# A change to a kernel

A Trainium2 kernel in raw Bass. Each change is traced through the code before it is run; then its result is given, and at the end why.

## The inputs

From the reference program:

~~~python
D_MODEL = 1024
BATCH = 1
SEQ = 512
DEPTH = 2
DA_HEADS = 8
DA_HEAD_DIM = 64
DA_WIDTH = DA_HEADS * 2 * DA_HEAD_DIM
SSD_WIDTH = D_MODEL
SSD_HEAD_DIM = 64
SSD_HEADS = SSD_WIDTH // SSD_HEAD_DIM
SSD_GROUPS = 2
SSD_STATE = 128
SSD_CONV = 4
SSD_CHUNK = 128
SSD_CONV_DIM = SSD_WIDTH + 2 * SSD_GROUPS * SSD_STATE
SW_HEADS = 16
SW_KV_HEADS = 2
SW_GQ = SW_HEADS // SW_KV_HEADS
SW_HEAD_DIM = 64
SW_WIDTH = SW_HEADS * SW_HEAD_DIM
SW_KV_WIDTH = SW_KV_HEADS * SW_HEAD_DIM
WINDOW = 128
Q_BLOCK = 128
EPS = 1e-5
N_EVEN = (DEPTH + 1) // 2
N_ODD = DEPTH // 2
EVEN_IN = 4 * DA_WIDTH + SSD_WIDTH + SSD_CONV_DIM + SSD_HEADS
EVEN_SPLITS = [DA_WIDTH, 2 * DA_WIDTH, 3 * DA_WIDTH, 4 * DA_WIDTH,
               4 * DA_WIDTH + SSD_WIDTH, 4 * DA_WIDTH + SSD_WIDTH + SSD_CONV_DIM]
ODD_IN = 2 * SW_WIDTH + 2 * SW_KV_WIDTH
ODD_SPLITS = [SW_WIDTH, SW_WIDTH + SW_KV_WIDTH, SW_WIDTH + 2 * SW_KV_WIDTH]
DEPTH_2 = 1
HEAD_DIM = 64
SB_HEADS = 4
DSA_HEADS = 4
NSA_HEADS = 4
def setup_inputs(seed=0):
    out = dict(first_inputs(seed))
    for name, value in second_inputs(seed + 1).items():
        if name != "x":
            out[name + "_2"] = value
    return out
def setup_inputs(seed=0):
    import zlib
    import numpy as np
    out = dict(_drawn_inputs(seed))
    spreads = {}
    factors = {'conv_b_a': 2.788,
     'ssd_norm_a': 3.955,
     'lambda_q1_a': 8.0,
     'lambda_k1_a': 8.0,
     'lambda_k2_a': 2.8,
     'subln_a': 6.812,
     'norm_c': 7.126,
     'b_in_c': 4.336,
     'cmp_pos_k_2': 8.0,
     'cmp_pos_v_2': 3.475,
     'norm_mem_q_2': 8.0,
     'norm_mem_kv_2': 6.816,
     'sinks_c': 4.913,
     'norm_ffn_2': 8.0}
    for name, (base, spread) in spreads.items():
        noise = np.random.default_rng([zlib.crc32(name.encode()), seed]).standard_normal(out[name].shape)
        drawn = base * np.exp(spread * noise) if base else spread * noise
        out[name] = __import__('jax').numpy.asarray(drawn.astype(out[name].dtype))
    for name, factor in factors.items():
        out[name] = (out[name] * factor).astype(out[name].dtype)
    return out
~~~

## The kernel

This version passes the check below. Parts that the changes do not touch are left out, as marked.

~~~python
import math
from contextlib import ExitStack
import concourse.bass as bass
import numpy as np
from concourse import mybir
F32 = mybir.dt.float32
F32R = mybir.dt.float32r
ALU = mybir.AluOpType
ACT = mybir.ActivationFunctionType
AXX = mybir.AxisListType.X
P = 128
D = 1024
S = 512
NT = S // P
# ... lines 15 to 23 left out
NFF = FF // P
N_CMP = 31
EPS_A = 1e-5
# ... lines 27 to 62 left out
def build(nc, w_dram, x_dram, mem_dram, const_dram, cols_dram, rows_dram, big_dram, out_dram):
    ctx = ExitStack()
    with ctx:
# ... lines 66 to 96 left out
        ps = ctx.enter_context(nc.psum_tensor("ps", [P, 8, 512], F32))
# ... lines 98 to 126 left out
        ss = small[:, 0:64]
        ms = small[:, 64:128]
# ... lines 129 to 140 left out
        def stream(sp, n_cut):
            end = min(cut_before[0] + n_cut + RAW, N_UNITS)
            for u in range(issued[0], end):
                if u >= RAW:
                    sp.wait_ge(lo_ready, u - RAW + 1)
                sp.dma_start(raw[:, u % RAW, :], w_dram[u]).then_inc(raw_loaded[u % RAW], 16)
            issued[0] = max(issued[0], end)
# ... lines 148 to 168 left out
                def _(sp):
                    for s in old_sems:
                        sp.sem_clear(s)
                    for p in parts:
                        p.sync(sp)
                    stream(sp, n_cut)
                    for p in parts:
                        p.store(sp)
                @block.tensor
                def _(pe):
                    for p in parts:
                        for _ in p.pe(pe) or ():
                            pass
                @block.scalar
                def _(act):
                    for p in parts:
                        for _ in p.act(act) or ():
                            pass
                @block.vector
                def _(dve):
                    for p in parts:
                        for _ in p.dve(dve) or ():
                            pass
                @block.gpsimd
                def _(pool):
                    for p in parts:
                        p.pool(pool)
            end_stage(n_cut)
        def end_stage(n_cut):
            cut_before[0] += n_cut
            first_unit[0] = cut_before[0] - 1
            for s in old_sems:
                nc.release_semaphore(s)
            old_sems.clear()
        class Part:
            cuts = 0
            def sync(self, sp):
                pass
            def store(self, sp):
                pass
            def pe(self, pe):
                pass
            def act(self, act):
                pass
            def dve(self, dve):
                pass
            def pool(self, pool):
                pass
# ... lines 217 to 220 left out
        tables_loaded = sem("tables_loaded")
# ... lines 222 to 224 left out
        class Setup(Part):
            def sync(self, sp):
                for t in range(NT):
                    sp.dma_start(x[:, t, :], x_dram[t * P:(t + 1) * P, :]).then_inc(x_tile[t], 16)
            def act(self, act):
                act.dma_start(consts[:, 0:P], const_dram[:, 0:P]).then_inc(const_loaded, 16)
                act.dma_start(cols[:, :], cols_dram).then_inc(small_loaded, 16)
                act.dma_start(rows[:, :], rows_dram.partition_broadcast(P)).then_inc(small_loaded, 16)
            def pe(self, pe):
                pe.wait_ge(const_loaded, 16)
            def dve(self, dve):
                dve.memset(neg_half, -0.5).then_inc(setup_chain, 1)
            def pool(self, pool):
                pool.wait_ge(setup_chain, 1)
        class Lambda(Part):
            def act(self, act):
                act.wait_ge(lam_dots, 2)
                act.activation(small[:, 334:336], small[:, 332:334], ACT.Exp).then_inc(lam_exps, 1)
                act.activation(small[:, 336:352], row("a_log"), ACT.Exp).then_inc(lam_exps, 1)
                act.wait_ge(tables_loaded, 16)
            def dve(self, dve):
# ... lines 246 to 256 left out
                   .then_inc(setup_chain, 1)
# ... lines 258 to 263 stand in the diff
                    sem(tag + n) for n in ("_squared", "_mean", "_rooted", "_scaled", "_turned", "_out_hi", "_out_lo"))
                self.src, self.nt, self.eps, self.gain, self.xs, self.ready = src, nt, eps, gain, xs, ready
                self.first, self.tables, self.after = first, tables, after
                self.n_tok = nt * P
                self.cuts = 0 if first is None else 1
                if after:
                    after.after = self
            def act(self, act):
                for t in range(self.nt):
                    if self.ready:
                        act.wait_ge(*self.ready(t))
                    act.activation(self.xs[:, t, :], self.src[:, t, :], ACT.Square, scale=D ** -0.5,
                                   accum_out=ss[:, t:t + 1])\
                       .then_inc(self.squared, 1)
                yield
                if self.tables:
                    act.dma_start(consts[:, P:], const_dram[:, P:]).then_inc(tables_loaded, 16)
# ... lines 281 to 287 left out
            def add_eps(self, dve, t):
                dve.wait_ge(self.squared, t + 1)
                dve.tensor_scalar(ms[:, t:t + 1], ss[:, t:t + 1], self.eps, None, ALU.add).then_inc(self.mean, 1)
# ... lines 291 to 294 left out
            def beside(self, dve, t, half):
# ... lines 296 to 317 left out
            def pool(self, pool):
                for t in range(self.nt):
                    pool.wait_ge(self.mean, t + 1)
                    pool.tensor_tensor(rs[:, t:t + 1], ms[:, t:t + 1], neg_half[:, 0:1], ALU.pow)\
                        .then_inc(self.rooted, 1)
# ... lines 323 to 331 left out
        class Projection(Part):
            def __init__(self, tag, stage, jobs, outs, nt=NT, banks=(0, 1, 2, 3, 4, 5, 6, 7), norm=None, low="dve", beside=None):
                self.done, self.out_act, self.out_dve = sem(tag + "_done"), sem(tag + "_out_act"), sem(tag + "_out_dve")
# ... lines 335 to 341 left out
                self.norm, self.low, self.beside = norm, low, beside
                self.widths, self.last_unit = [], []
                u = 0
                for job in jobs:
# ... lines 346 to 348 left out
                        self.last_unit.append(u - 1)
# ... lines 350 to 355 stand in the diff
                    who = self.outs[j][0]
                    n = sum(o[0] == who for o in self.outs[:j + 1])
                    pe.wait_ge(self.out_act if who == "act" else self.out_dve, n)
            def pe(self, pe):
                u, i, n_tok = self.u0, 0, self.nt * P
                for job in self.jobs:
                    if job[0] == "F":
                        self.emptied(pe, i)
                        w = unit(pe, u)
                        for k in range(KD):
                            if self.norm and i == 0:
                                pe.wait_ge(self.norm.out_lo, k + 1)
# ... lines 368 to 373 left out
                        z.then_inc(self.done, 1)
# ... lines 375 to 381 left out
                    for k in range(KD):
                        if k % bk == 0:
                            w = unit(pe, u)
                        for t in range(self.nt):
# ... lines 386 to 390 left out
                            if k == KD - 1:
                                z.then_inc(self.done, 1)
# ... lines 393 to 396 left out
            def act(self, act):
                for f in range(self.n + 1):
                    if f < self.n:
                        cut_high(act, self.u0 + f + 1)
                    for i, (who, what, dst, arg) in enumerate(self.outs):
                        if who != "act" or self.last_unit[i] != f - 1:
                            continue
                        act.wait_ge(self.done, i + 1)
# ... lines 405 to 442 left out
            def pool(self, pool):
                if self.low == "pool":
                    for f in range(1, self.n + 1):
                        cut_low(pool, self.u0 + f)
        class Combine(Part):
            def __init__(self, tag, stage, y, nk, x_back=0, before=None):
                self.done, self.out_dve = sem(tag + "_done"), sem(tag + "_out_dve")
                self.u0, self.y, self.nk, self.x_back, self.before = START[stage], y, nk, x_back, before
                self.cuts = nk - 1
                self.after = None
            def ready(self, t):
                return self.out_dve, 2 * t + 2
            def act(self, act):
                for k in range(1, self.nk):
                    cut_high(act, self.u0 + k)
# ... lines 458 to 493 left out
        class Turn(Part):
            def __init__(self, tag, src, dst, nk, gain=None, gate=None):
                self.turned, self.silued, self.gated, self.out_hi, self.out_lo = (
                    sem(tag + n) for n in ("_turned", "_silued", "_gated", "_out_hi", "_out_lo"))
                self.src, self.dst, self.nk, self.gate, self.silus_issued = src, dst, nk, gate, False
                self.gain = gain or (lambda k: 1.0)
            def pe(self, pe):
                for k in range(self.nk):
                    for t in range(NT):
                        last = pe.transpose(ps[:, k, t * P:(t + 1) * P], self.src(t, k), ident)
                    last.then_inc(self.turned, 1)
# ... lines 505 to 531 left out
            def pool(self, pool):
                for k in range(self.nk if self.gate else 0):
                    pool.wait_ge(self.out_hi, k + 1)
                    pool.tensor_tensor(self.dst(k)[1], self.gate(k), self.dst(k)[0].bitcast(F32),
                                       ALU.subtract).then_inc(self.out_lo, 1)
# ... lines 537 to 542 stand in the diff
            NS = 2
            NP = 4
            LAG = 3 if maps == 2 else 4
            NPT = LAG - 1
            fills = fill.n if fill else 0
            def first_turn(step):
                return min(step, n) * fill.pe_turns // n
# ... lines 550 to 559 left out
            scored, maxed, expd, mixed, turned, pT_out, valued, out_done, dve_chain, esunk, squared = (
                sem(tag + "_" + m) for m in names)
            def score(i, m):
                return ps[:, (i % NS) * maps + m, 0:units[i]["w"]]
            def prob(i, m):
                a = ((i % NP) * maps + m) * 512
                return scr[:, a:a + units[i]["w"]]
            def pT(i):
                a = (i % NPT) * 512
                return big_row[:, a:a + 512] if maps == 2 else scr[:, 2048 + a:2560 + a]
            def stat(first, i, m=None):
# ... lines 571 to 590 stand in the diff
                    for step in range(n + LAG):
                        if step < n:
                            i, u = step, units[step]
                            if i >= NS:
                                pe.wait_ge(expd if u["mask"] is None else maxed, i - NS + 1)
                            for m in range(maps):
# ... lines 597 to 600 left out
                        if 2 <= step < n + 2:
                            i, u = step - 2, units[step - 2]
                            pe.wait_ge(mixed if maps == 2 else expd, i + 1)
# ... lines 604 to 609 left out
                        if step >= LAG:
# ... lines 611 to 617 left out
                                                 u["v"][b], start=b == 0, stop=b == nb - 1)
# ... lines 619 to 626 stand in the diff
                    for step in range(n + (LAG + 2 if squares else 2)):
# ... lines 628 to 649 left out
                        if squares and step >= LAG + 2:
                            i, u = step - LAG - 2, units[step - LAG - 2]
                            act.wait_ge(out_done, i + 1)
                            if i:
                                act.wait_ge(squared, i)
                            act.activation(junk[:, :], u["out"], ACT.Square, accum_out=squares(i))\
# ... lines 656 to 663 stand in the diff
                    def beside_turns(step):
                        return (min(step + 1, n) * lead.turns // n - min(step, n) * lead.turns // n) if lead else 0
                    if lead:
                        next(beside)
# ... lines 668 to 716 left out
                    for _ in filler or ():
# ... lines 718 to 724 stand in the diff
            NP = min(4, (4096 - 2 * width) // (2 * width))
# ... lines 726 to 728 left out
            fills = fill.n if fill else 0
            def first_turn(step):
                return min(step, fill.span or n) * fill.pe_turns // (fill.span or n)
# ... lines 732 to 738 left out
                sem(tag + "_" + m) for m in names)
# ... lines 740 to 748 left out
            def stat(first, i, m=None):
# ... lines 750 to 769 stand in the diff
                    for step in range(n + LAG):
                        if step < n:
                            i, u = step, units[step]
                            if i >= NS:
                                pe.wait_ge(expd if u["mask"] is None else maxed, i - NS + 1)
# ... lines 775 to 809 left out
                        if joint:
                            for _ in range(pe_turns(step, 1)):
# ... lines 812 to 819 stand in the diff
                    for step in range(n + 2):
                        if rest and step in (3, 5):
                            rest.later_act(act, 11 + (step - 3) // 2)
                        for _ in range(turns(step)):
                            next(filler, None)
                        for g, heads_g in enumerate(groups):
# ... lines 826 to 838 left out
                            if step < n:
                                i, u = step, units[step]
                                act.wait_ge(maxed, i + 1)
                                for m in heads_g:
# ... lines 843 to 845 left out
                                    whole = u["mask"] is None
# ... lines 847 to 849 left out
                                if g == ng - 1:
# ... lines 851 to 858 stand in the diff
                    def beside_turns(step):
                        return lead.rounds(step + 1) - lead.rounds(step) if lead else 0
                    if lead:
                        next(beside)
# ... lines 863 to 866 left out
                    for step in range(n + LAG + 1):
# ... lines 868 to 902 left out
                        if rest and step == 3:
                            rest.later(dve, 11)
                        if fill and step == 0:
                            fill.prepare(dve)
                        for _ in range(turns(step)):
                            next(filler, None)
                        for _ in range(beside_turns(step)):
                            next(beside, None)
                    for _ in filler or ():
# ... lines 912 to 918 stand in the diff
        qT, kT, gT = part(Q, [8, S]), part(K, [8, S]), part(G, [8, S])
        v_tok, z_tok = part(V, [NT, D]), part(Z, [NT, D])
        xbc = part(XBC, [12, S])
        dt_T = small[:, 400:912]
        jobs = [("F",)] * 16 + [("T", 512, 2)] * 4 + [("F",)]
        outs = [("act" if j % 2 == 0 else "dve", "copy", qT[:, j, :], 0.125 * 2.0 ** (j + 1)) for j in range(8)]
        outs += [("act" if j % 2 == 0 else "dve", "copy", kT[:, j, :], 1.0) for j in range(8)]
        for tok, what in ((v_tok, "copy"), (z_tok, "silu")):
            for c in range(2):
                for t in range(NT):
                    who = "act" if what == "silu" or t % 2 == 0 else "dve"
# ... lines 930 to 936 stand in the diff
        fill_a = Projection("in_a2", "in_a2", [("F",)] * 12, outs, banks=(6, 7), low="pool")
        fill_g = Projection("in_a3", "in_a3", [("F",)] * 8, [("dve", "gate", gT[:, j, :], 1.0) for j in range(8)],
                            banks=(2, 3), low="pool")
        tanhed = sem("tanhed")
        units = []
        for h in range(DA_H):
            for t in range(NT):
                w = (t + 1) * P
                units.append(dict(q=[token(qT[m * 64:m * 64 + 64, h, :], t) for m in range(2)],
                                  k=[kT[m * 64:m * 64 + 64, h, 0:w] for m in range(2)], w=w,
# ... lines 947 to 953 stand in the diff
        sl_mean, sl_rooted, sl_scaled, silu_done = (
            sem(m) for m in ("sl_mean", "sl_rooted", "sl_scaled", "silu_done"))
# ... lines 956 to 958 left out
        class GateFill(Part):
            cuts = fill_g.n
# ... lines 961 to 965 left out
            def act_turn(self, act):
# ... lines 967 to 970 left out
                if j >= 0:
                    act.wait_ge(fill_g.done, j + 1)
                    act.activation(gate_a[:, j, :], fill_g.bank(j, S), ACT.Tanh, scale=0.5).then_inc(tanhed, 1)
            def dve_turn(self, dve, j):
                dve.wait_ge(tanhed, j + 1)
                dve.scalar_tensor_tensor(gate_a[:, j, :], gate_a[:, j, :], 1.0, fill_g.bank(j, S), ALU.add, ALU.mult)\
                   .then_inc(fill_g.out_dve, 1)
            started_pe, turns_act = False, 0
        gates = GateFill()
# ... lines 980 to 986 stand in the diff
            def act(self, act):
# ... lines 988 to 992 left out
                gates.act_turn(act)
                for j in range(12):
                    act.activation(xbc[:, j, :], xbc[:, j, :], ACT.Silu).then_inc(silu_done, 1)
            def pool(self, pool):
                pool.wait_ge(sl_mean, 1)
                for t in range(NT):
                    pool.tensor_tensor(rs[:, t * 8:t * 8 + 8], ms[:, t * 8:t * 8 + 8], neg_half[:, 0:8], ALU.pow)\
                        .then_inc(sl_rooted, 1)
                cut_low(pool, fill_g.u0 + 1)
            def scale(self, eng, t):
                eng.wait_ge(sl_rooted, t + 1)
                ya_t = heads_a[:, t * 8:t * 8 + 8, :]
                eng.tensor_tensor(ya_t, ya_t, rs[:, t * 8:t * 8 + 8].unsqueeze(2).broadcast_to([P, 8, P]),
# ... lines 1006 to 1019 stand in the diff
# ... lines 1020 to 1035 left out
        def times_dt(eng, t, done):
            eng.tensor_tensor(xdt[:, t, :].rearrange("p (h d) -> p h d", h=SSD_H),
                              xs_tok[:, t, :].rearrange("p (h d) -> p h d", h=SSD_H),
                              dtv[:, t * 16:(t + 1) * 16].unsqueeze(2).broadcast_to([P, SSD_H, SSD_P]),
                              ALU.mult).then_inc(done, 1)
# ... lines 1041 to 1120 left out
            def pool(self, pool):
                cut_low(pool, fill_g.u0 + 2)
                pool.wait_ge(xs_out_act, 4)
                pool.wait_ge(xs_out_dve, 4)
                times_dt(pool, NT - 1, xdt_pool)
                cut_low(pool, fill_g.u0 + 3)
# ... lines 1127 to 1425 left out
            def pool(self, pool):
                for k in range(8):
                    if k == 4:
                        pool.wait_ge(gs_mean, 1)
                        pool.tensor_tensor(rs[:, 0:8], ms[:, 0:8], neg_half[:, 0:8], ALU.pow).then_inc(gs_rooted, 1)
                    pool.wait_ge(self.ya_hi_out, k + 1)
                    pool.tensor_tensor(h_lo[:, k, :], gate_a[:, k, :], h_hi[:, k, :].bitcast(F32),
                                       ALU.subtract).then_inc(self.ya_lo_out, 1)
        out_a = OutA()
        norm_c = Norm("norm_c", x, NT, EPS_A, "norm_c", part(12288, [NT, D]), out_a.ready,
# ... lines 1436 to 1445 left out
        jobs = [("F",)] * 10
        outs = [("dve", "bias", k_once, (col("bk"), 1.0)), ("dve", "bias", v_once, (col("bv"), 1.0))]
# ... lines 1448 to 1450 left out
        queries_c = sem("queries_c")
        class Stacks:
# ... lines 1453 to 1455 left out
            def later_act(self, act, f):
                i = f - 2
                if i == 0 or 2 <= i < 10:
                    whole, _, hi = self.source(i)
                    act.wait_ge(in_c.out_dve, i + 1)
# ... lines 1461 to 1477 left out
            def later(self, dve, f):
                i = f - 2
                if i == 0 or 2 <= i < 10:
                    whole, lo, hi = self.source(i)
                    dve.wait_ge(c_hi, 2 if i == 0 else 2 * i)
                    for m, r in enumerate(HALVES):
                        dve.tensor_tensor(lo[r, :], whole[r, :], hi[r, m, :].bitcast(F32), ALU.subtract)\
                           .then_inc(c_lo, 1)
        stacks = Stacks()
        in_c = Projection("in_c", "in_c", jobs, outs, banks=(0, 1, 2, 3, 4, 5, 6), norm=norm_c, beside=stacks)
        class KeyCopies(Part):
            def act(self, act):
                act.wait_ge(values_turned, 1)
                act.activation(v_tok, ps[:, 7, :].rearrange("p (t d) -> p t d", t=NT), ACT.Copy)
            def pe(self, pe):
                pe.wait_ge(norm_c.out_lo, 8)
                pe.wait_ge(in_c.out_dve, 2)
                for t in range(NT):
# ... lines 1496 to 1503 stand in the diff
        units = []
        for h in range(0, SW_H, 2):
            kv = h // 8
            for t in range(NT):
                lo = max(t - 1, 0) * P
                w = (t + 1) * P - lo
                units.append(dict(q=[token(q_stack[:, h + m, :], t) for m in range(2)],
                                  halves=[half[:, kv, lo:lo + w] for half in (k_his, k_los)], w=w,
                                  ready=(queries_c, 32 * (h // 2 + 1)),
                                  mask=const("sw")[:, 2 * P - w:],
# ... lines 1514 to 1516 left out
# ... lines 1517 to 1523 stand in the diff
        out_c = Combine("out_c", "out_c", lambda k: (h_hi[:, k, :], h_lo[:, k, :]), 8, before=turn_c)
        class RowNorm(Part):
            def __init__(self, tag, eps, after, loads, store=False):
                self.squared, self.mean, self.rooted, self.scaled = (
                    sem(tag + m) for m in ("_squared", "_mean", "_rooted", "_scaled"))
                self.eps, self.storing, self.before, self.loads = eps, store, after, loads
                after.after = self
            def act(self, act):
                for t in range(NT):
                    act.wait_ge(*self.before.ready(t))
                    act.activation(scr[:, t * D:(t + 1) * D], x[:, t, :], ACT.Square, scale=D ** -0.5,
                                   accum_out=ss[:, 32 + t:33 + t])\
                       .then_inc(self.squared, 1)
            def pool(self, pool):
                for t in range(NT):
                    pool.wait_ge(self.mean, t + 1)
                    pool.tensor_tensor(rs[:, 32 + t:33 + t], ms[:, 32 + t:33 + t], neg_half[:, 0:1], ALU.pow)\
                        .then_inc(self.rooted, 1)
# ... lines 1542 to 1545 left out
            def add_eps(self, dve, t):
                dve.wait_ge(self.squared, t + 1)
                dve.tensor_scalar(ms[:, 32 + t:33 + t], ss[:, 32 + t:33 + t], self.eps, None, ALU.add)\
                   .then_inc(self.mean, 1)
            def beside(self, dve, t, half):
# ... lines 1551 to 1556 left out
            def dve(self, dve):
                self.add_eps(dve, NT - 1)
                self.scale(dve, NT - 1)
            def store(self, sp):
                if self.storing:
                    for t in range(NT):
                        sp.wait_ge(self.scaled, t + 1)
                        sp.dma_start(out_dram[t * P:(t + 1) * P, :], x[:, t, :]).then_inc(stored, 16)
                    sp.wait_ge(stored, 16 * NT)
        class TwoNorms(Norm):
            def __init__(self, tag, eps_x, eps, gain, xs, after, first):
                super().__init__(tag, x, NT, eps, gain, xs, after.ready, first=first, after=after)
                self.weighted, self.squared_x, self.eps_in, self.both, self.root_x, self.x_out = (
                    sem(tag + m) for m in ("_weighted", "_squared_x", "_eps_in", "_both", "_root_x", "_x_out"))
                self.eps_x = eps_x
# ... lines 1572 to 1590 left out
            def pool(self, pool):
                for t in range(NT):
                    pool.wait_ge(self.both, t + 1)
                    pool.tensor_tensor(rs[:, t:t + 1], ms[:, t:t + 1], neg_half[:, 0:1], ALU.pow)\
                        .then_inc(self.rooted, 1)
                pool.wait_ge(self.mean, 1)
                pool.tensor_tensor(rs[:, 32:36], ms[:, 32:36], neg_half[:, 0:4], ALU.pow).then_inc(self.root_x, 1)
# ... lines 1598 to 1608 left out
            def beside(self, dve, t, half):
# ... lines 1610 to 1650 left out
        class Mixer(Part):
# ... lines 1652 to 1739 left out
            def dve(self, dve):
                for f in range(self.n + 1):
# ... lines 1742 to 1744 left out
                    if 0 <= j < N_ROPE:
                        dve.wait_ge(self.done, j + 1)
# ... lines 1747 to 1754 left out
                    elif 0 <= j < N_FT and j % 2 == 0:
                        dve.wait_ge(self.done, j + 1)
# ... lines 1757 to 1761 left out
                for t in range(NT):
                    dve.wait_ge(self.done, N_FT + t + 1)
# ... lines 1764 to 1775 left out
        fill_m2 = Projection("in_m2", "in_m2", [("F",)] * 10,
# ... lines 1777 to 1785 left out
        sb_masks, sb_sum_of, sb_hi = (sem(m) for m in ("sb_masks", "sb_sum_of", "sb_hi"))
# ... lines 1787 to 1801 stand in the diff
                        next(filler)
# ... lines 1803 to 1836 left out
                for h in range(4):
# ... lines 1838 to 1840 left out
                    fill_unit()
# ... lines 1842 to 1849 stand in the diff
                        act.wait_ge(sb_z, 4 * h + 4)
# ... lines 1851 to 1873 left out
                for h in range(4):
# ... lines 1875 to 1878 left out
                    if h < 3:
                        exponential(h + 1)
                        logarithm(h + 1)
# ... lines 1882 to 1889 stand in the diff
                        dve.wait_ge(sb_sum, 4 * (h - 1))
# ... lines 1891 to 1909 left out
                for h in range(4):
# ... lines 1911 to 1915 left out
                    if h < 3:
# ... lines 1917 to 1923 stand in the diff
        ix_scored, ix_relu, ix_sum, ix_top, ix_sel, gate_m2 = (
            sem(m) for m in ("ix_scored", "ix_relu", "ix_sum", "ix_top", "ix_sel", "gate_m2"))
        fill_m3 = Projection("in_m3", "in_m3", [("F",)] * 14,
                             [("act", "tanh", gm[:, 10 + j, :], 0.5) for j in range(14)], banks=(6, 7), low="pool")
# ... lines 1928 to 1953 left out
        class Selection:
# ... lines 1955 to 1959 left out
            def sync(self, sp):
                sp.dma_start(mem_x, mem_dram.rearrange("(t p) d -> p t d", p=P)).then_inc(mem_loaded, 16)
                sp.dma_start(big_row[:, :], big_dram[1, :].partition_broadcast(P)).then_inc(big_loaded, 16)
            def pool(self, pool, fill):
                for f in range(1, fill.n + 1):
                    cut_low(pool, fill.u0 + f)
                    if f == 7:
                        make_blocks(pool)
# ... lines 1968 to 2026 left out
        units = []
# ... lines 2028 to 2094 left out
        class GatesThenBlocks(Part):
            n = cuts = fill_m3.n + Compression.n
            u0, blocks, rest = fill_m3.u0, Compression(), 12
# ... lines 2098 to 2100 left out
            def pe(self, pe):
                yield from fill_m3.pe(pe)
                for _ in range(self.rest):
                    yield
                yield from self.blocks.pe(pe)
            def act(self, act):
                gate_turns = fill_m3.act(act)
                for _ in range(fill_m3.n):
                    next(gate_turns)
                    yield
                for _ in gate_turns:
                    pass
                yield from self.blocks.act(act)
            def dve(self, dve):
                for _ in range(fill_m3.n):
                    yield
                yield from self.blocks.dve(dve)
        for t in range(NT):
            w = (t + 1) * P
            for h in (0, 2):
                units.append(dict(q=[token(ft[r, h // 2, :], t) for r in HALVES], k=[ft[r, 6, 0:w] for r in HALVES],
                                  w=w, mask=selected(t) if t else const("causal")[:, S - w:S], slope=[1.0, 1.0],
                                  v=[[tv[:, b, 256:320]] * 2 for b in range(t + 1)],
# ... lines 2124 to 2130 stand in the diff
            sem(m) for m in cs_names)
# ... lines 2132 to 2142 left out
        fill_kv = Projection(
            "mem_kv", "mem_kv", [("F",)] * 2 + [("T", 256, 4)],
# ... lines 2145 to 2156 stand in the diff
                        next(filler)
# ... lines 2158 to 2173 left out
                for t in range(NT):
                    last = pe.matmul(ps[:, 2 + t // 2, t % 2 * 256:(t % 2 + 1) * 256],
                                     cs_turned_p[:, t * P:(t + 1) * P], vc_diag, start=True, stop=True)
                    if t % 2:
# ... lines 2178 to 2185 stand in the diff
                act.activation(cs_flat, cs_flat, ACT.Exp).then_inc(cs_exp, 1)
                next(filler)
                for _ in norm:
                    pass
                act.wait_ge(cs_turned, 1)
# ... lines 2191 to 2201 stand in the diff
                    ins.then_inc(cs_chain, 1)
# ... lines 2203 to 2210 left out
                norm = norm_kv.dve(dve)
# ... lines 2212 to 2223 left out
                filler = fill_kv.dve(dve)
                next(filler)
                next(filler)
                for i in range(2):
                    dve.wait_ge(cs_valued, i + 1)
                    dve.tensor_tensor(o_abc[:, 2 * i:2 * i + 2, 512:768], ps[:, 2 + i, :].rearrange("p (t d) -> p t d", t=2),
# ... lines 2230 to 2236 stand in the diff
                      lambda k: (o_parts[0][:, k, :], o_parts[1][:, k, :]), 6)
# ... lines 2238 to 2241 left out
        class Up(Part):
            cuts, nk = 6, 8
# ... lines 2244 to 2318 left out
        fill_q = Projection("mem_q2", "mem_q2", [("F",)], [("dve", "copy", mem_q[:, 1, :], 0.125)], banks=(6, 7))
        fill_q.span, fill_q.starts = 3, (0, KD - 1)
        units = []
        for h in (0, 2):
            for t in range(NT):
                units.append(dict(q=[token(mem_q[r, h // 2, :], t) for r in HALVES],
                                  k=[mem_kT[r, h // 2, :] for r in HALVES], w=2 * P, mask=None,
                                  v=[[mem_v[:, b, (h + m) * 64:(h + m + 1) * 64] for m in range(2)] for b in range(2)],
# ... lines 2327 to 2333 stand in the diff
                          before=turn_m)
# ... lines 2335 to 2339 left out
        class FeedForward(Part):
            done, silu, prod, hi, lo = (sem(m) for m in ("ff_done", "ff_silu", "ff_prod", "ff_hi", "ff_lo"))
            cuts = 2 * NFF
            u0 = START["ffn_in"]
            def pe(self, pe):
                for i in range(2 * NFF):
# ... lines 2346 to 2355 left out
                    z.then_inc(self.done, 1)
            def act(self, act):
                for j in range(NFF + 1):
                    if j < NFF:
                        cut_high(act, self.u0 + 2 * j + 1)
                        act.wait_ge(self.done, 2 * j + 1)
# ... lines 2362 to 2368 left out
            def dve(self, dve):
                for j in range(NFF + 1):
                    if j < NFF:
                        cut_low(dve, self.u0 + 2 * j + 1)
                        cut_low(dve, self.u0 + 2 * j + 2)
                        dve.wait_ge(self.done, 2 * j + 2)
# ... lines 2375 to 2424 left out
    stream = []
# ... lines 2426 to 2490 left out
        [tiles(a["norm_a"][0]), tiles(a["norm_c"][0]), tiles(a["norm_mix_2"][0]), tiles(a["norm_mem_q_2"][0]),
         tiles(a["norm_mem_kv_2"][0]), tiles(a["norm_ffn_2"][0]), tiles(a["ssd_norm_a"][0]), tiles(a["subln_a"][0]),
         conv_w, tiles(a["conv_b_a"][0]), tiles(bc[0:1024]),
         tiles(bc[1024:1280]), pos,
         tiles(bc[1280:2304]), a["cmp_w2_k_2"][0], a["cmp_w2_k_2"][0], a["cmp_w2_v_2"][0]], 1))
# ... lines 2496 to 2509 left out
~~~

## The check

Each version is built for the chip and then run in the instruction-level simulator with its race detector on. The run must end, and the outputs must be finite and agree with the reference within bounds. A version can fail by a data race, a semaphore race, a deadlock, NaN or inf, wrong values, a read of memory that it has not written, or a refusal by the build. The simulator fills memory that was never written with NaN and refuses most reads of bytes that still belong to an earlier tile. The race detector takes semaphore waits and drains, with what follows from them, as order. Queue order serves between TensorE's matmuls and transposes, except in the row-tile case below; on another engine it does not order a compute instruction's write after an earlier compute instruction's read, whatever the distance. It also counts as data races, when nothing orders them, two engines on one PSUM bank and 32-partition quadrant, reads included; two matmuls from different row tiles of one tiling mode into one bank and quadrant; and two Pool instructions in which different Q7 cores both read or both write the same 16 partitions, the cores being counted from each operand's start partition. A wait on an engine's compute instruction covers its earlier compute instructions. Most reads of SBUF or PSUM bytes last written under another tensor's name are refused, padding included.

## Change 1, to the kernel above

~~~diff
--- before.py
+++ after.py
@@ -258,6 +258,9 @@
                 dve.wait_ge(setup_chain, 4)
                 dve.tensor_scalar(neg_lam, small[:, 352:353], LAMBDA_INIT, -1.0, ALU.add, ALU.mult)\
                    .then_inc(sub_ready, 1)
+                dve.wait_ge(tables_loaded, 16)
+            def pe(self, pe):
+                pe.wait_ge(tables_loaded, 16)
         class Norm(Part):
             def __init__(self, tag, src, nt, eps, gain, xs, ready=None, first=None, tables=False, after=None):
                 (self.squared, self.mean, self.rooted, self.scaled, self.turned, self.out_hi, self.out_lo) = (
@@ -350,6 +353,11 @@
                 assert u == self.n and len(self.widths) == len(outs), (tag, u, self.n)
             def bank(self, i, n):
                 return ps[:, self.banks[i % len(self.banks)], 0:n]
+            def all_read(self, pe):
+                for who, done in (("act", self.out_act), ("dve", self.out_dve)):
+                    n = sum(o[0] == who for o in self.outs)
+                    if n:
+                        pe.wait_ge(done, n)
             def emptied(self, pe, i):
                 j = i - len(self.banks)
                 if j >= 0:
@@ -537,6 +545,11 @@
             def wait_bank(self, pe, b):
                 if b < self.nk:
                     pe.wait_ge(self.gated if self.gate else self.out_lo, b + 1)
+        class Emptied(Part):
+            def __init__(self, projection):
+                self.projection = projection
+            def pe(self, pe):
+                self.projection.all_read(pe)
         def attend(tag, units, maps=1, fill=None, squares=None, lead=None):
             n = len(units)
             t_bank, nb_t, o_bank, nb_o = (2, 2, 4, 2) if maps == 1 else (4, 1, 5, 1)
@@ -571,20 +584,18 @@
                 a = first + (2 * (i % 4) if maps == 2 else i % 8)
                 return small[:, a:a + maps] if m is None else small[:, a + m:a + m + 1]
             NMAX, DEN, RDEN, ESINK, RATIO = 300, 308, 316, 324, 354
-            with nc.Block() as block:
-                @block.sync
-                def _(sp):
+            class Attention(Part):
+                cuts = fills
+                squares_done = squared, n
+                def sync(self, sp):
                     if lead:
                         lead.sync(sp)
-                    stream(sp, fills)
-                @block.gpsimd
-                def _(pool):
+                def pool(self, pool):
                     if lead:
                         lead.pool(pool, fill)
                     elif fill:
                         fill.pool(pool)
-                @block.tensor
-                def _(pe):
+                def pe(self, pe):
                     filler = fill.pe(pe) if fill else None
                     if lead:
                         lead.pe(pe, filler)
@@ -619,8 +630,7 @@
                             last.then_inc(valued, 1)
                     for _ in filler or ():
                         pass
-                @block.scalar
-                def _(act):
+                def act(self, act):
                     filler = fill.act(act) if fill else None
                     if lead:
                         lead.act(act, filler)
@@ -656,8 +666,7 @@
                                .then_inc(squared, 1)
                     for _ in filler or ():
                         pass
-                @block.vector
-                def _(dve):
+                def dve(self, dve):
                     links = [0]
                     filler = fill.dve(dve) if fill else None
                     beside = lead.dve(dve, filler) if lead else None
@@ -718,7 +727,7 @@
                         pass
                     for _ in beside or ():
                         pass
-            end_stage(fills)
+            return Attention()
         def attend_pairs(tag, units, width, fill=None, lead=None, rest=None):
             n = len(units)
             NS, LAG = 2, 3
@@ -750,20 +759,17 @@
                 a = first + 2 * (i % 4)
                 return small[:, a:a + 2] if m is None else small[:, a + m:a + m + 1]
             NMAX, DEN, RDEN, ESINK = 300, 308, 316, 324
-            with nc.Block() as block:
-                @block.sync
-                def _(sp):
+            class Pairs(Part):
+                cuts = fills
+                def sync(self, sp):
                     if lead:
                         lead.sync(sp)
-                    stream(sp, fills)
-                @block.gpsimd
-                def _(pool):
+                def pool(self, pool):
                     if lead:
                         lead.pool(pool, fill)
                     elif fill:
                         fill.pool(pool)
-                @block.tensor
-                def _(pe):
+                def pe(self, pe):
                     filler = fill.pe(pe) if fill else None
                     if lead:
                         lead.pe(pe, filler)
@@ -812,8 +818,7 @@
                                 next(filler, None)
                     for _ in filler or ():
                         pass
-                @block.scalar
-                def _(act):
+                def act(self, act):
                     filler = fill.act(act) if fill else None
                     if lead:
                         lead.act(act, filler)
@@ -851,8 +856,7 @@
                                     last.then_inc(expd, 1)
                     for _ in filler or ():
                         pass
-                @block.vector
-                def _(dve):
+                def dve(self, dve):
                     links = [0]
                     filler = fill.dve(dve) if fill else None
                     beside = lead.dve(dve, filler) if lead else None
@@ -912,7 +916,7 @@
                         pass
                     for _ in beside or ():
                         pass
-            end_stage(fills)
+            return Pairs()
         def token(ap, t):
             return ap[:, t * P:(t + 1) * P]
         Q, K, V, G, Z, XBC = 0, 4096, 8192, 12288, 16384, 20480
@@ -930,7 +934,7 @@
                     outs.append((who, what, tok[:, t, c * 512:(c + 1) * 512], 1.0))
         outs += [("dve", "copy", dt_T[:, :], 1.0)]
         norm_a = Norm("norm_a", x, NT, EPS_A, "norm_a", part(G, [NT, D]), lambda t: (x_tile[t], 16), first=0, tables=True)
-        run(Setup(), norm_a, Projection("in_a", "in_a", jobs, outs, norm=norm_a), Lambda())
+        first_projection = Projection("in_a", "in_a", jobs, outs, norm=norm_a)
         y_a = x
         conv_chain = sem("conv_chain")
         outs = [("dve", "conv", xbc[:, j, :], (4 * j, j, conv_chain)) for j in range(12)]
@@ -947,7 +951,7 @@
                                   mask=const("alibi")[:, S - w:S], slope=2.0 ** -(h + 1),
                                   v=[v_tok[:, b, h * P:(h + 1) * P] for b in range(t + 1)], dv=P,
                                   out=y_a[:, t, h * P:(h + 1) * P]))
-        attend("da", units, maps=2, fill=fill_a, squares=lambda i: ss[:, i % NT * 8 + i // NT:i % NT * 8 + i // NT + 1])
+        first_attention = attend("da", units, maps=2, fill=fill_a, squares=lambda i: ss[:, i % NT * 8 + i // NT:i % NT * 8 + i // NT + 1])
         dta = small[:, 400:464]
         dtv = small[:, 464:528]
         decays = small[:, 528:720]
@@ -980,7 +984,7 @@
         class DtAndScale(Part):
             def pe(self, pe):
                 for t in range(NT):
-                    last = pe.transpose(ps[:, 7, t * 16:(t + 1) * 16], dt_T[0:16, t * P:(t + 1) * P],
+                    last = pe.transpose(ps[:, 0, t * 16:(t + 1) * 16], dt_T[0:16, t * P:(t + 1) * P],
                                         ident[0:16, 0:16])
                 last.then_inc(dt_turned, 1)
                 gates.pe_turns(pe, 8)
@@ -1006,14 +1010,15 @@
                                   ALU.mult).then_inc(sl_scaled, 1)
             def dve(self, dve):
                 v, nabs, relu = small[:, 720:784], small[:, 784:848], small[:, 848:912]
-                dve.tensor_scalar(ms[:, 0:32], ss[:, 0:32], 1.0 / P, EPS_A, ALU.mult, ALU.add).then_inc(sl_mean, 1)
                 dve.wait_ge(dt_turned, 1)
                 dve.tensor_tensor(v.rearrange("p (t h) -> p t h", t=NT),
-                                  ps[:, 7, 0:64].rearrange("p (t h) -> p t h", t=NT),
+                                  ps[:, 0, 0:64].rearrange("p (t h) -> p t h", t=NT),
                                   row("dt_bias").unsqueeze(1).broadcast_to([P, NT, 16]), ALU.add).then_inc(dt_chain, 1)
                 dve.wait_ge(dt_chain, 1)
                 dve.scalar_tensor_tensor(nabs, v, -1.0, v, ALU.mult, ALU.min).then_inc(dt_biased, 1)
                 dve.tensor_scalar(relu, v, 0.0, None, ALU.max).then_inc(dt_chain, 1)
+                dve.wait_ge(*first_attention.squares_done)
+                dve.tensor_scalar(ms[:, 0:32], ss[:, 0:32], 1.0 / P, EPS_A, ALU.mult, ALU.add).then_inc(sl_mean, 1)
                 for t in range(NT):
                     self.scale(dve, t)
                 dve.wait_ge(dt_ln, 1)
@@ -1496,8 +1501,6 @@
                     last = pe.transpose(ps[:, 7, t * P:(t + 1) * P], v_once[:, t * P:(t + 1) * P], ident)
                 last.then_inc(values_turned, 1)
                 pe.wait_ge(keys_c, 96)
-        run(gates, DtAndScale(), TokenMajor(), Chunks(), out_a, norm_c,
-            in_c, KeyCopies())
         fill_c = Projection("in_c2", "in_c2", [("F",)] * 8,
                             [("dve", "bias", gT[:, j, :], (col("bg", j), 1.0)) for j in range(8)],
                             banks=(6, 7), low="pool")
@@ -1517,7 +1520,9 @@
                                   sink=[row("sinks")[:, h + m:h + m + 1] for m in range(2)],
                                   neg_sink=[neg_sink[:, h + m:h + m + 1] for m in range(2)]))
         fill_c.span = len(units) + 2
-        attend_pairs("sw", units, 2 * P, fill=fill_c, rest=stacks)
+        run(Setup(), norm_a, first_projection, Lambda(), Emptied(first_projection), first_attention, gates, DtAndScale(), TokenMajor(), Chunks(), out_a, norm_c,
+            in_c, KeyCopies(),
+            attend_pairs("sw", units, 2 * P, fill=fill_c, rest=stacks))
         recycle()
         turn_c = Turn("oc", lambda t, k: o_tok[:, t, k * P:(k + 1) * P], lambda k: (h_hi[:, k, :], h_lo[:, k, :]), 8,
                       gate=lambda k: gT[:, k, :])
@@ -1787,15 +1792,11 @@
         def spl(half, h, b, first):
             a = tri_at[b] + first * P - b * P
             return half[:, h % 2, a:tri_at[b] + S - b * P]
-        with nc.Block() as block:
-            @block.sync
-            def _(sp):
-                stream(sp, fill_m2.n)
-            @block.gpsimd
-            def _(pool):
+        class StickBreaking(Part):
+            cuts = fill_m2.n
+            def pool(self, pool):
                 fill_m2.pool(pool)
-            @block.tensor
-            def _(pe):
+            def pe(self, pe):
                 filler = fill_m2.pe(pe)
                 def fill_unit():
                     for _ in range(KD):
@@ -1842,8 +1843,7 @@
                     values(h)
                     if h < 3:
                         fill_unit()
-            @block.scalar
-            def _(act):
+            def act(self, act):
                 filler = fill_m2.act(act)
                 def magnitude(h):
                     for b in range(NT):
@@ -1882,8 +1882,7 @@
                         next(filler)
                 for _ in filler:
                     pass
-            @block.vector
-            def _(dve):
+            def dve(self, dve):
                 filler = fill_m2.dve(dve)
                 def softplus(h):
                     if h >= 2:
@@ -1917,7 +1916,7 @@
                         softplus(h + 1)
                 for _ in filler:
                     pass
-        end_stage(fill_m2.n)
+        run(StickBreaking())
         sel = arena[:, 25088:26624]
         sel_at = (None, 0, 256, 640)
         relu_at = ((), (0, 256, 512, 768), (1024, 1408, 1792, 2176), (2560, 3072, 3584, 0))
@@ -2124,7 +2123,7 @@
                                   out=o_abc[:, t, 256 + h * 64:256 + (h + 2) * 64]))
                 if t:
                     units[-1]["mask_ready"] = (ix_sel, t)
-        attend_pairs("swa", units, S, fill=GatesThenBlocks(), lead=Selection())
+        run(attend_pairs("swa", units, S, fill=GatesThenBlocks(), lead=Selection()))
         cs_names = ["cs_scored", "cs_chain", "cs_shifted", "cs_exp", "cs_prob", "cs_turned", "cs_pT", "cs_valued",
                     "cs_out"]
         cs_scored, cs_chain, cs_shifted, cs_exp, cs_prob, cs_turned, cs_pT, cs_valued, cs_out = (
@@ -2145,12 +2144,9 @@
             [("act", "copy", mem_kT[:, 0, :], 1.0), ("dve", "copy", mem_kT[:, 1, :], 1.0),
              ("act", "copy", mem_v[:, 0, :], 1.0), ("dve", "copy", mem_v[:, 1, :], 1.0)], nt=2, banks=(0, 1, 5, 6),
             norm=norm_kv)
-        with nc.Block() as block:
-            @block.sync
-            def _(sp):
-                stream(sp, fill_kv.n)
-            @block.tensor
-            def _(pe):
+        class CompressedKeys(Part):
+            cuts = fill_kv.n
+            def pe(self, pe):
                 filler = fill_kv.pe(pe)
                 def fill_unit():
                     for _ in range(KD):
@@ -2178,8 +2174,7 @@
                         last.then_inc(cs_valued, 1)
                 for _ in filler:
                     pass
-            @block.scalar
-            def _(act):
+            def act(self, act):
                 norm, filler = norm_kv.act(act), fill_kv.act(act)
                 next(norm)
                 act.wait_ge(cs_shifted, 1)
@@ -2191,11 +2186,9 @@
                 act.activation(cs_turned_p, ps[:, 4, :], ACT.Copy).then_inc(cs_pT, 1)
                 for _ in filler:
                     pass
-            @block.gpsimd
-            def _(pool):
+            def pool(self, pool):
                 norm_kv.pool(pool)
-            @block.vector
-            def _(dve):
+            def dve(self, dve):
                 links = [0]
                 def link(ins):
                     links[0] += 1
@@ -2230,7 +2223,7 @@
                                       o_abc[:, 2 * i:2 * i + 2, 512:768], ALU.add).then_inc(cs_out, 1)
                 for _ in filler:
                     pass
-        end_stage(fill_kv.n)
+        run(CompressedKeys())
         o_parts = halves("o_abc", ARENA, ARENA + 3072, 6)
         recycle()
         turn_o = Turn("om", lambda t, k: o_abc[:, t, k * P:(k + 1) * P],
@@ -2327,7 +2320,7 @@
                                   out=o_mem[:, t, h * 64:(h + 2) * 64]))
                 if h:
                     units[-1]["ready"] = (fill_q.out_dve, 1)
-        attend_pairs("mem", units, 2 * P, fill=fill_q)
+        run(attend_pairs("mem", units, 2 * P, fill=fill_q))
         turn_m = Turn("omem", lambda t, k: o_mem[:, t, k * P:(k + 1) * P],
                       lambda k: (om_parts[0][:, k, :], om_parts[1][:, k, :]), 2)
         mem_out = Combine("mem_out", "mem_out", lambda k: (om_parts[0][:, k, :], om_parts[1][:, k, :]), 2,
~~~

### Trace

1. The hunks in order.
- `Lambda`: new waits on `tables_loaded` for DVE and PE.
- `Projection.all_read` and the new part `Emptied`: PE waits on `out_act`/`out_dve`.
- `attend` and `attend_pairs`: return parts `Attention` and `Pairs` instead of opening blocks; `squares_done = squared, n`.
- `first_projection` and `first_attention`: built now, emitted later.
- `DtAndScale`: transposes and their DVE read move from PSUM bank 7 to bank 0; the `ms[:, 0:32]` write moves below the bias work and waits for `squares_done`.
- The `run` call moves down and joins four blocks: first projection, "da" attention, gates to `KeyCopies`, and "sw" attention.
- `StickBreaking`, `CompressedKeys`, and the "swa" and "mem" calls: each is still its own block, through `run`.

2. `Lambda` waits. Act issues the table DMA with `.then_inc(tables_loaded, 16)` in norm_a, ahead of `Lambda` on its queue. The three engines' waits want 16, the full count of one DMA. The masks in `consts[:, P:]` are therefore loaded before attention reads them. No cycle: the DMA waits for none of these engines after its issue.

3. `neg_lam` is written on DVE and was read across a barrier. Does a DVE read lack a wait? The later maxima on DVE increment `maxed`, Act waits for it and increments `expd`, and DVE mixes after `expd`. A wait on an engine's compute instruction covers its earlier compute instructions, so Act's wait for `maxed` covers the `neg_lam` write, provided the mix follows `expd` as `mixed` suggests.

4. `Emptied(first_projection)`. The outputs number 8 + 8 + 16 + 1 = 33 over eight banks. `all_read` counts every "act" and every "dve" entry and PE waits for both totals. All eight banks are then read, and `qT`, `kT`, `v_tok` and `dt_T` are written, before the first score of "da". Closed for that seam.

5. "da" to `DtAndScale`. `fill_a` uses banks 6 and 7, 12 jobs, so its last result may still be unread when PE reaches the dt transposes; bank 7 would be exposed. Bank 0 last held scores of unit 30, since `(i % NS) * maps` gives 0 for even i and 2 for unit 31. PE waits `mixed` up to 32 before the final turns, which follows the exps of units 30 and 31. Bank 0 and the gate banks 2 and 3 are free. DVE's read of bank 0 is held by `dt_turned`. The next user of bank 0 is in left-out lines; the xbc transposes would wait for `silu_done`, which Act issues after its softplus input if it waits for `dt_biased`. That wait is not printed.

6. `ss` and `x`. Act writes 32 sums, the last with `squared` = 32. DVE waits `(squared, 32)` before reading `ss[:, 0:32]` and before `scale` overwrites x. Pool waits `sl_mean` before writing `rs`, and that covers DVE's earlier reads; Act's are covered through `squared`. Act waits only on `out_done` for these squares, so the moved wait forms no cycle.

7. xbc: written by DVE conv outputs inside "da", silued by Act afterwards. Any wait of Act on a DVE increment in `DtAndScale` covers those earlier DVE instructions. The likely one is among the left-out lines.

8. Last seam: `in_c, KeyCopies(), attend_pairs("sw", ...)`. There is no `Emptied(in_c)` here. `in_c` has ten outputs and `banks=(0, 1, 2, 3, 4, 5, 6)`. Output i sits in bank i % 7: output 0 bank 0, 1 bank 1, 2..6 banks 2..6, then output 7 bank 0, output 8 bank 1, output 9 bank 2. DVE drains them (`later_act` waits `in_c.out_dve` at i + 1, so output 9 means count 10).

9. What does PE wait for after the matmuls of job 9? Following the printed `act` loop, iteration f cuts unit `u0 + f + 1` and then drains the output whose last unit is f - 1. If DVE, the default `low="dve"`, follows the same loop, unit 9 is cut at f = 8, before output 7 is drained. PE can then finish job 9 with only outputs 0..6 known to be read. Its own bank rule for job 9 is j = 2, a wait for 3 outputs.

10. `KeyCopies.pe` waits `norm_c.out_lo` 8, `in_c.out_dve` 2, writes bank 7, then waits `keys_c` 96. Two outputs read is far below 8, 9 or 10. The key copies derive from output 0. Nothing printed connects them to outputs 7..9.

11. "sw" on PE. The visible guard is `if i >= NS: pe.wait_ge(expd ... maxed, i - NS + 1)` with NS = 2. Units 0 and 1 skip it. Their ready value is `(queries_c, 32 * (h // 2 + 1))` = 32, the first query pair, from output 2. The score banks' formula is left out; the single-attention form uses the low banks 0 to 3, and `fill_c` takes 6 and 7. With low banks, unit 0 writes bank 0 and unit 1 the following bank or pair.

12. Can that overlap a DVE read? DVE may be reading output 7 from bank 0 (all 128 partitions), 8 from bank 1 or 9 from bank 2 for the bias add. The Trainium skill's PSUM page says that TensorE writing and VectorE reading one bank and quadrant at once raises `PSUM_COLLISION` and gives wrong data; nothing arbitrates. The old block end held this order. From unit 2 the DVE-to-PE waits cover all of in_c's DVE work, but units 0 and 1 remain open. The `rest` work does not help: `later` for f = 11 starts at step 3.

13. Is bank 7 also exposed? Act's `v_tok` copy has no increment, but its later exps raise `expd`, and PE needs that before turns and values. The fill's first job uses bank 6, whose output 6 was already drained. That one closes.

14. `StickBreaking`, `CompressedKeys` and the single-call runs keep their block ends. Their cuts are `fill_m2.n` and `fill_kv.n`, as before; Pool work is carried over. Deferred closures read `units` and `fill` as arguments of their builders, so later rebinding does not reach them.

15. Weighing. The first seam has its drain wait, the second moved its bank, and the "in_c" to "sw" seam has neither. The forecast is a PSUM data race between the first "sw" score matmuls and DVE's drain of in_c outputs 7 to 9. The doubt lies in the left-out score bank formula and the left-out waits of the query copies.

Verdict before the run: it fails with a data race (chance of passing: 35 in 100).

### Result

The version failed with a data race.

~~~text
PsumBankConflict: PSUM bank conflict (core 0): PE WRITE(ps) and the earlier DVE READ(ps) both use PSUM bank 0, partitions 0-31, and nothing orders them: the earlier instruction is DVE instruction #545 and engine PE is only synchronized with DVE instructions through #544.
Prior Instruction I-6038 : DVE TensorScalarPtr wait:S[in_c_done]>=8 out=[dt.float32@arena_54_set+2560:[[26624, 128], [1, 512]]] in=[dt.float32@ps_set:[[4096, 128], [1, 512]], dt.float32@cols_61_set+122:[[359, 128], [1, 1]], dt.float32@consts_59_set+3589:[[3592, 128], [1, 1]]] op0=AluOpType.add reverse0=False op1=AluOpType.mult reverse1=False apply_transpose=False is_tensor_scalar_addr=False is_scalar_tensor_tensor=False is_tensor_tensor_scan=False negate_second_output=False  update:S[in_c_out_dve]++1
Current Instruction I-3133 :  PE Matmult wait:S[queries_c]>=32 out=[dt.float32@ps_set:[[4096, 128], [1, 128]]] in=[dt.float32r@k_his_69_set:[[1024, 128], [1, 128]], dt.float32r@q_stack_71_set:[[8192, 128], [1, 128]]] start_tensor_calc=True stop_tensor_calc=False tile_size=(128, 128) tile_position=(0, 0) 
~~~

## Trying a fix

Steps 8 to 12 found this fault. DVE #545, waiting `in_c_done` >= 8, reads output 7 from bank 0; PE's score after `queries_c` >= 32 writes there, synchronized only through #544. PE needs `in_c`'s full drain before "sw"; `Emptied(in_c)` also covers outputs 8 and 9.

~~~diff
--- before.py
+++ after.py
@@ -1522,5 +1522,5 @@
         fill_c.span = len(units) + 2
         run(Setup(), norm_a, first_projection, Lambda(), Emptied(first_projection), first_attention, gates, DtAndScale(), TokenMajor(), Chunks(), out_a, norm_c,
-            in_c, KeyCopies(),
+            in_c, KeyCopies(), Emptied(in_c),
             attend_pairs("sw", units, 2 * P, fill=fill_c, rest=stacks))
         recycle()
~~~

PE now waits for every output of `in_c` after its key transposes and before the first "sw" score, so all seven projection banks are read. Those drains needed no "sw" work when the block ended there, so no cycle should arise. The remaining risk is a race at the same joined seam in left-out lines, such as reuse of `scr`, `o_tok` or `gT` by Act or DVE, which this first fault may have hidden. Chance of passing: 72 in 100.

The patched version passed the check.

The pass confirms that draining `in_c` before "sw" ends the race with no deadlock; the patched version was not run on a chip. This cures the fault. It also orders the first scores after the drains of outputs 8 and 9. Whether all of that order is needed depends on the score bank formula of `attend_pairs`, which is left out. A wait for `in_c.out_dve` 10 at the end of `KeyCopies.pe` is another place. The forecast's "key transposes" are wrong: `KeyCopies.pe` transposes `v_once`, the values.

## Why change 1 failed

The deciding rule, one PSUM bank and quadrant for one engine at a time, stands in the message and the Trainium skill's PSUM page. There, an overlap raises `PSUM_COLLISION` and colliding readers mostly get wrong data, so the results on a chip could be wrong. The block end between `in_c` and "sw" ordered the pair before the change. Not run on a chip.

The trace in hindsight. The cause was reached. Steps 9 to 12 decided it, and they hold. The message confirms bank 0 for the first score, which step 11 had assumed from the single-attention form.

Step 6 is false in "Act waits only on `out_done` for these squares": the code also has `act.wait_ge(squared, i)` for i above 0, on its own earlier square. The finding of no cycle stands.

Steps 3, 5 and 7 rested partly on left-out waits. The patched version keeps those places, so the checker accepts them. Step 12 also named outputs 8 and 9 in banks 1 and 2; the message reports only output 7.

To carry over. When separate blocks are merged, list for each seam the last PSUM outputs of the earlier part by bank. Compare them with the first waits of the next part, including the first units that a ring guard such as `i >= NS` skips.
